# A change to a kernel

A Trainium2 kernel in raw Bass. Each change is traced through the code before it is run; then its result is given, and at the end why.

## The inputs

From the reference program:

~~~python
D_MODEL = 1024
BATCH = 1
SEQ = 512
DEPTH = 1
N_MIXERS = 2
RMS_EPS = 1e-6
MLA_HEADS = 8
QK_NOPE_DIM = 128
QK_ROPE_DIM = 64
V_HEAD_DIM = 128
Q_LORA_RANK = 384
KV_LORA_RANK = 256
ROPE_THETA = 10000.0
Q_BLOCK = 128
MLA_WIDTH = MLA_HEADS * V_HEAD_DIM
MLA_QK_DIM = QK_NOPE_DIM + QK_ROPE_DIM
MLA_IN_WIDTH = Q_LORA_RANK + KV_LORA_RANK + QK_ROPE_DIM + MLA_WIDTH
HYENA_WIDTH = D_MODEL
HYENA_ORDER = 2
SHORT_CONV = 3
POS_EMB_DIM = 33
POS_BANDS = (POS_EMB_DIM - 1) // 2
FILTER_HIDDEN = 64
N_DIRS = 2
DECAY_TARGET = 1e-2
FAST_DECAY_PCT = 0.3
SLOW_DECAY_PCT = 1.5
MIN_DECAY = math.log(DECAY_TARGET) / SLOW_DECAY_PCT
MAX_DECAY = math.log(DECAY_TARGET) / FAST_DECAY_PCT
FILTER_OUT_GAIN = 0.05
HYENA_IN_WIDTH = (HYENA_ORDER + 1) * HYENA_WIDTH + HYENA_WIDTH
GLA_HEADS = 4
GLA_DK = D_MODEL // 2
GLA_DV = D_MODEL
GLA_GATE_RANK = 16
GLA_TAU = 16.0
GLA_CHUNK = 64
DSA_HEADS = 8
DSA_HEAD_DIM = 128
DSA_LATENT = 256
IDX_HEADS = 8
IDX_DIM = 64
DSA_TOPK = 256
def setup_inputs(seed=0):
    out = dict(first_inputs(seed))
    for name, value in second_inputs(seed + 1).items():
        if name != "x":
            out[name + "_2"] = value
    return out
def setup_inputs(seed=0):
    import zlib
    import numpy as np
    out = dict(_drawn_inputs(seed))
    spreads = {}
    factors = {'l0_norm': 8.0,
     'l0_q_norm': 8.0,
     'l0_kv_norm': 8.0,
     'final_norm': 10.643,
     'gla_w_gate_up_2': 3.104,
     'gla_b_gate_2': 8.0,
     'gla_norm_g_2': 19.182,
     'dsa_kv_norm_g_2': 4.52,
     'norm2_g_2': 8.96}
    for name, (base, spread) in spreads.items():
        noise = np.random.default_rng([zlib.crc32(name.encode()), seed]).standard_normal(out[name].shape)
        drawn = base * np.exp(spread * noise) if base else spread * noise
        out[name] = __import__('jax').numpy.asarray(drawn.astype(out[name].dtype))
    for name, factor in factors.items():
        out[name] = (out[name] * factor).astype(out[name].dtype)
    return out
~~~

## The kernel

This version passes the check below. Parts that the changes do not touch are left out, as marked.

~~~python
from contextlib import ExitStack
import numpy as np
import concourse.bass as bass
from concourse import mybir
F32 = mybir.dt.float32
F32R = mybir.dt.float32r
U32 = mybir.dt.uint32
ALU = mybir.AluOpType
ACT = mybir.ActivationFunctionType
AXX = mybir.AxisListType.X
P = 128
T = 512
# ... lines 13 to 38 left out
NVEC = _at
# ... lines 40 to 53 left out
IT = {}
for _i, (_name, _k, _) in enumerate(PLAN):
    IT[_name, _k] = _i
SPLIT = [_i for _i, _item in enumerate(PLAN) if _item[0] != "w_ada"]
TURN = {_i: _n for _n, _i in enumerate(SPLIT)}
class Sig:
# ... lines 60 to 63 left out
    def of(self, step):
        self.n += self.by
        if self.counting:
            assert step not in self.at, step
            self.at[step] = self.n
        assert self.at[step] == self.n, step
        return self.sem
    def __getitem__(self, step):
        return self.sem, self.at.get(step, 1) if self.counting else self.at[step]
    def all(self):
        return self.sem, max(self.at.values(), default=0)
class Waits:
    def __init__(self, engine):
        self.engine, self.passed = engine, {}
    def wait_ge(self, *steps):
        for sem, value in steps:
            if self.passed.get(sem.name, 0) < value:
                self.passed[sem.name] = value
                self.engine.wait_ge(sem, value)
class Counted:
    def then_inc(self, sem, by=1):
        return self
    def matmul(self, *args, **kwargs):
        return self
    def wait_ge(self, *args):
        return self
# ... lines 90 to 94 left out
        self.free, self.of = free, {}
    def fill(self, q, step):
        b, emptied = self.free.pop(0)
        self.of[step] = b
        for sig, name in emptied:
            q.wait_ge(sig[name])
        return b
    def give(self, step, *emptied):
        self.free.append((self.of[step], emptied))
# ... lines 104 to 120 left out
    def __init__(self, base, n, first=0):
        self.base, self.n, self.first = base, n, first
# ... lines 123 to 125 left out
def build(nc, ins, out):
    ctx = ExitStack()
    with ctx:
# ... lines 129 to 139 left out
        vec = sb("vec", 128)
        ada = sb("ada", 48)
        mod = sb("mod", 16)
        stat = sb("stat", 32)
# ... lines 144 to 151 left out
        l0_banks, mla_banks, out_banks, gla_banks, sel_banks = (Banks(free) for _ in range(5))
# ... lines 153 to 158 left out
        def V(name, j):
            o, _ = VEC[name]
            return vec[:, o + j:o + j + 1]
        def AD(part, k):
            return ada[:, part * 8 + k:part * 8 + k + 1]
# ... lines 164 to 172 left out
        stat_a, stat_b, eps = stat[:, 0:16], stat[:, 16:32], stat[:, 29:30]
        in_x = [sig(f"in_x{i}", 16) for i in range(8)]
        in_vec, in_cst, in_rope, in_rel = (sig(n, 16) for n in ("in_vec", "in_cst", "in_rope", "in_rel"))
# ... lines 176 to 178 left out
        in_ada = [sig(f"in_ada{i}", 16) for i in range(3)]
# ... lines 180 to 186 left out
        pe_l0, act_l0, dve_l0, pool_l0 = (sig(n) for n in ("pe_l0", "act_l0", "dve_l0", "pool_l0"))
# ... lines 188 to 210 left out
        def by_half(i):
            name, k, _ = PLAN[i]
            return name not in ("l0_uq", "l0_ukv", "w_small") and not (name == "w_gla" and k % 3 == 1)
        def load_raw(e, q, i):
            name, k, _ = PLAN[i]
            if i >= NR:
                if i - NR in TURN:
                    q.wait_ge(act_hi[i - NR, 1], dve_lo[i - NR, 1])
                else:
                    q.wait_ge(dve_gla["ada", i - NR])
            e.dma_start(raw_at(i), ins[name] if k is None else ins[name][k]).then_inc(in_raw[i % NR].of(i), 16)
        def split_hi(e, q, i, halves=(0, 1)):
            (hi, _), src, n = hi_lo(i), raw_at(i), PLAN[i][2] // 2
            for half in halves:
                q.wait_ge(in_raw[i % NR][i], *before(i, half))
                s = slice(half * n, half * n + n)
                e.activation(hi[:, s], src[:, s], ACT.Copy).then_inc(act_hi.of((i, half)))
# ... lines 228 to 248 left out
        def square_sums(e, q, b, g, src, first):
            q.wait_ge(in_cst["cst"])
            for qt in range(NT):
                m = mul(e, b[:, 4 * g + qt:4 * g + qt + 1], src[:, qt * P:(qt + 1) * P], ones[:, 0:1],
                        first and qt == 0)
            return m
# ... lines 255 to 258 left out
        def root(e, q, dst, sums, n):
            q.wait_ge(dve_l0["eps"])
            return e.activation(dst, sums, ACT.Sqrt, bias=eps, scale=1.0 / n)
        def ready_root(e, q):
            q.wait_ge(in_cst["cst"])
            e.activation(stat[:, 30:31], ones[:, 0:1], ACT.Sqrt)
        def copy(e, dst, src):
            return e.activation(dst, src, ACT.Copy)
        loc = Local(L)
        cq, ckv, kpe, gate = loc(1536), loc(1024), loc(T), loc(4096)
        l0_dg, l0_tmp, l0_sum = loc(T), loc(4 * T), loc(T)
        silc = loc(1024)
# ... lines 271 to 280 stand in the diff
        def sync_l0(e, q):
            for k in range(8):
                e.dma_start(xt(k), ins["xT"][k * P:(k + 1) * P]).then_inc(in_x[k].of("x"), 16)
                if k == 3:
                    e.dma_start(raw[:, 1024:2048], ins["l0_in"][0][:, 1024:2048]).then_inc(in_raw[0].of(0), 16)
            e.dma_start(cst[:, 0:384], ins["consts"][:, 0:384]).then_inc(in_cst.of("cst"), 16)
            load_raw(e, q, 1)
            load_raw(e, q, 2)
            e.dma_start(rope, ins["rope"]).then_inc(in_rope.of("rope"), 16)
            e.dma_start(silc, ins["c_rows"]).then_inc(in_c.of("l0"), 16)
# ... lines 291 to 301 left out
        def load_ada(e, q, i):
            if i >= 3:
                q.wait_ge(dve_l0["ada", i - 3])
            e.dma_start(ada_w[i % 3], ins["w_ada"][i // 2][:, i % 2 * 1024:(i % 2 + 1) * 1024]
                        ).then_inc(in_ada[i % 3].of(i), 16)
        def tensor_l0(e, q):
            for ch in range(14):
                i = IT["l0_in", ch // 2]
                b = l0_banks.fill(q, ("in", ch))
                if ch == 0:
                    for c in range(2):
                        q.wait_ge(act_l0["first", c], dve_l0["first", c])
                        m = mm3(e, q, b, chunk(i, 0), X, x_ready, 8, range(4 * c, 4 * c + 4))
                    m.then_inc(pe_l0.of(("in", ch)))
                else:
                    project(e, q, b, i, ch % 2, X, x_ready).then_inc(pe_l0.of(("in", ch)))
                spent[i, ch % 2] = pe_l0, ("in", ch)
                l0_banks.give(("in", ch), (act_l0, "pe") if ch == 5 else (dve_l0, ("leave", ch)))
                if ch == 3:
                    b = l0_banks.fill(q, "x sum")
                    q.wait_ge(pool_l0["sum", 6])
                    square_sums(e, q, b, 0, l0_sum, True)
                    q.wait_ge(act_l0["square", 7])
                    square_sums(e, q, b, 0, l0_sq[0], False).then_inc(pe_l0.of("x sum"))
                    l0_banks.give("x sum", (act_l0, "x root"))
                if ch == 4:
                    b = l0_banks.fill(q, "x root")
# ... lines 329 to 340 stand in the diff
                    mul(e, b, swap, l0_pet, True, True).then_inc(pe_l0.of("swap"))
                    l0_banks.give("swap", (dve_l0, "swap"))
                if ch == 11:
                    for g in range(2):
                        b = l0_banks.fill(q, ("c root", g))
                        q.wait_ge(dve_l0["c recip"])
# ... lines 347 to 356 stand in the diff
                if k < 2:
                    (hi, _), o = hi_lo(0), slice(k * 512, (k + 1) * 512)
                    q.wait_ge(in_first[k]["quarter"])
                    copy(e, hi[:, o], raw[:, o]).then_inc(act_l0.of(("first", k)))
                if k == 5:
                    split_hi(e, q, 0, (1,))
            for k in range(8):
                if k >= 3:
                    q.wait_ge(pool_l0["sum", k - 2])
                e.activation(l0_sq[(k - 1) % 2] if k else l0_sum, xt(k), ACT.Square).then_inc(act_l0.of(("square", k)))
                if k in (2, 5):
                    split_hi(e, q, 1, (k // 3,))
            q.wait_ge(in_c["l0"])
            e.activation(silc, silc, ACT.Silu).then_inc(act_l0.of("silc"))
            for ch in range(14):
                if ch > 1:
                    split_hi(e, q, ch // 2 + 1, (ch % 2,))
                if ch == 3:
                    q.wait_ge(pe_l0["x sum"])
                    root(e, q, stat_a[:, 0:4], l0_banks.of["x sum"][:, 0:4], 1024).then_inc(act_l0.of("x root"))
                if ch == 4:
# ... lines 378 to 385 stand in the diff
                if ch == 7:
                    for n in range(2):
                        rows = slice(64 * n, 64 * n + 64)
# ... lines 389 to 395 stand in the diff
                if ch >= 6:
                    g = gate[:, (ch - 6) * T:(ch - 5) * T]
                    q.wait_ge(dve_l0["leave", ch])
                    e.activation(g, g, ACT.Silu).then_inc(act_l0.of(("gate", ch - 6)))
                if ch == 11:
                    for j in range(5):
                        q.wait_ge(dve_l0["c norm", j])
# ... lines 403 to 408 stand in the diff
                q.wait_ge(in_x[k]["x"], act_l0["x", k])
                hi, lo = X(k)
                e.scalar_tensor_tensor(lo, xt(k), V("l0_norm", k), F(hi), ALU.mult, ALU.subtract).then_inc(dve_l0.of(("x", k)))
                if k < 2:
                    (hi, lo), o = hi_lo(0), slice(k * 512, (k + 1) * 512)
                    q.wait_ge(act_l0["first", k], in_first[k]["quarter"])
                    e.tensor_tensor(lo[:, o], raw[:, o], F(hi[:, o]), ALU.subtract).then_inc(dve_l0.of(("first", k)))
# ... lines 416 to 418 left out
            for ch in range(14):
                if ch > 1:
                    split_lo(e, q, ch // 2 + 1, (ch % 2,))
                if ch == 3:
                    q.wait_ge(act_l0["x root"])
                    e.reciprocal(stat_a[:, 0:4], stat_a[:, 0:4]).then_inc(dve_l0.of("x recip"))
                if ch == 4:
                    q.wait_ge(act_l0["R"], in_rope["rope"])
                for j in (() if ch < 4 else range(5) if ch == 4 else (ch,)):
                    q.wait_ge(pe_l0["in", j])
                    b = l0_banks.of["in", j]
                    if j < 5:
                        e.tensor_tensor(latent(j), b, R, ALU.mult).then_inc(dve_l0.of(("leave", j)))
                    elif j == 5:
                        q.wait_ge(act_l0["pe"])
                        e.tensor_tensor(kpe, l0_pet, cosT, ALU.mult).then_inc(dve_l0.of(("leave", j)))
# ... lines 435 to 440 stand in the diff
                    q.wait_ge(dve_l0["swap"])
                    e.tensor_tensor(kpe, kpe, l0_dg2[:, 0:T], ALU.add).then_inc(dve_l0.of("k turned"))
                    q.wait_ge(dve_l0["k turned"])
                    e.tensor_tensor(kpe, kpe, R, ALU.mult).then_inc(dve_l0.of("kpe"))
                if ch == 7:
                    for j in range(2):
                        rows = slice(64 * j, 64 * j + 64)
                        hi, lo = KZ(j)
                        q.wait_ge(act_l0["kpe", j], dve_l0["kpe"], pool_l0["zeros"])
                        e.tensor_tensor(lo[rows], kpe[rows], F(hi[rows]), ALU.subtract).then_inc(dve_l0.of(("kpe", j)))
                if ch == 9:
                    q.wait_ge(act_l0["c root", 1])
                    e.reciprocal(stat_b[:, 0:8], stat_b[:, 0:8]).then_inc(dve_l0.of("c recip"))
                if ch == 11:
                    for j in range(5):
                        g = j // 3
                        gain = V("l0_kv_norm", j - 3) if g else V("l0_q_norm", j)
                        q.wait_ge(pe_l0["c root", g])
                        e.scalar_tensor_tensor(latent(j), latent(j), gain, l0_banks.of["c root", g], ALU.mult, ALU.mult
                                               ).then_inc(dve_l0.of(("c norm", j)))
                if ch == 12:
                    for j in range(5):
                        hi, lo = CQ(j)
# ... lines 464 to 474 stand in the diff
        def pool_l0_sums(e, q):
            e.memset(F(kz[:, :]), 0.0).then_inc(pool_l0.of("zeros"))
            for k in range(1, 7):
                q.wait_ge(act_l0["square", k], *([pool_l0["sum", k - 1]] if k > 1 else [act_l0["square", 0]]))
                e.tensor_tensor(l0_sum, l0_sum, l0_sq[(k - 1) % 2], ALU.add).then_inc(pool_l0.of(("sum", k)))
        loc = Local(L)
# ... lines 481 to 491 left out
        def c_ready(k):
            return act_l0["c", k], dve_l0["c", k]
        def kv_ready(k):
            return act_l0["c", 3 + k], dve_l0["c", 3 + k]
        def og_ready(k):
            return act_mla["og", k], dve_mla["og", k]
        def load_ahead(e, q, first, last):
            for i in range(first, last + 1):
# ... lines 500 to 502 left out
        def tensor_mla(e, q):
# ... lines 504 to 567 left out
            q.wait_ge(act_l0["kpe", 1], dve_l0["kpe", 1])
# ... lines 569 to 587 left out
        def scalar_mla(e, q):
            def head(hd):
                if hd % 2 == 0:
# ... lines 591 to 593 left out
                    copy(e, qraw, mla_banks.of["qp", hd]).then_inc(act_mla.of(("qp", hd)))
                for what, at in (("q", QN), ("k", KN)):
# ... lines 596 to 598 left out
                    copy(e, at(0)[0], mla_banks.of[what, hd]).then_inc(act_mla.of((what, hd)))
                if hd % 2 == 0:
                    q.wait_ge(dve_mla["q turned", hd])
                    copy(e, QP(0)[0], qp).then_inc(act_mla.of(("q turned", hd)))
# ... lines 603 to 609 left out
            def soften(hd):
                for qt in range(NT):
# ... lines 612 to 615 left out
                    e.activation(mla_p[qt][hd % 2], mla_banks.of["s", hd, qt], ACT.Exp, bias=st[:, 1:2], scale=mla_scale,
                                 accum_out=st[:, 2:3]).then_inc(act_mla.of(("exp", hd, qt)))
            def finish(hd):
                q.wait_ge(dve_mla["o", hd])
                copy(e, Y0(hd)[0], og).then_inc(act_mla.of(("og", hd)))
            q.wait_ge(pe_l0.all(), dve_l0.all())
# ... lines 622 to 640 left out
        def vector_mla(e, q):
            def head(hd):
# ... lines 643 to 654 left out
                if hd % 2 == 0:
# ... lines 656 to 660 left out
                    e.tensor_tensor(qp, qp, rtmp, ALU.add).then_inc(dve_mla.of(("q turned", hd)))
# ... lines 662 to 704 left out
            q.wait_ge(pe_l0.all(), act_l0.all())
# ... lines 706 to 734 left out
        def sync_out(e, q):
            load_ahead(e, q, 20, 22)
            q.wait_ge(dve_mla.all())
            e.dma_start(cst[:, 256:NCONST], ins["consts"][:, 384:128 + NCONST]).then_inc(in_rel.of("rel"), 16)
        def tensor_out(e, q):
# ... lines 740 to 749 left out
            for g in range(2):
# ... lines 751 to 753 left out
                q.wait_ge(act_out["square", 14 + g])
                square_sums(e, q, b, 0, out_part[2 + g], False).then_inc(pe_out.of(("sum", g)))
# ... lines 756 to 759 left out
        def scalar_out(e, q):
            q.wait_ge(pe_mla.all(), dve_mla.all())
            ready_root(e, q)
            q.wait_ge(dve_out["gain and eps"])
            e.activation(gain_eps, gain_eps, ACT.Sqrt).then_inc(act_out.of("gain"))
            q.wait_ge(act_out["gain"])
            for m in range(8):
# ... lines 767 to 771 left out
                for g in range(2):
# ... lines 773 to 775 left out
                    e.activation(square_at(n), xt(m), ACT.Square, scale=1.0 if g else gain_eps[:, m:m + 1]
                                 ).then_inc(act_out.of(("square", n)))
            q.wait_ge(pe_out["sum", 0])
            e.activation(stat_a[:, 0:4], out_banks.of["norm", 0][:, 0:4], ACT.Sqrt, bias=eps_squared, scale=1.0 / 1024
                         ).then_inc(act_out.of(("root", 0)))
            q.wait_ge(pe_out["sum", 1])
            root(e, q, stat_a[:, 4:8], out_banks.of["norm", 1][:, 0:4], 1024).then_inc(act_out.of(("root", 1)))
# ... lines 783 to 806 left out
        def vector_out(e, q):
            q.wait_ge(pe_mla.all(), act_mla.all())
            e.memset(eps_squared, EPS * EPS).then_inc(dve_out.of("eps squared"))
            e.tensor_tensor(gain_eps, n_vec["final_norm"], n_vec["final_norm"], ALU.mult).then_inc(dve_out.of("gain squared"))
            q.wait_ge(dve_out["gain squared"])
            e.tensor_scalar(gain_eps, gain_eps, EPS, None, ALU.add).then_inc(dve_out.of("gain and eps"))
            for m in range(8):
# ... lines 814 to 816 left out
                e.tensor_tensor(xt(m), xt(m), out_banks.of["out", m], ALU.add).then_inc(dve_out.of(("x2", m)))
            split_lo(e, q, IT["w_gla", 0], (0,))
            q.wait_ge(dve_l0["ada bias"])
# ... lines 820 to 823 left out
            for g in range(2):
                q.wait_ge(act_out["root", g])
# ... lines 826 to 829 left out
        def pool_out_sums(e, q):
            for n in range(2, 14):
                g = n % 2
                q.wait_ge(act_out["square", n], pool_out["sum", n - 2] if n >= 4 else act_out["square", g])
                e.tensor_tensor(out_sum[g], out_sum[g], square_at(n), ALU.add).then_inc(pool_out.of(("sum", n)))
# ... lines 835 to 849 left out
        def sync_gla(e, q):
            load_ahead(e, q, 23, 23)
            e.dma_start(wgu[64:80, :], ins["gate_up"]).then_inc(in_gate_up.of("gate_up"), 16)
# ... lines 853 to 855 left out
            e.dma_start(gla_silc, ins["c_rows"]).then_inc(in_c.of("gla"), 16)
            load_ahead(e, q, 24, 51)
        def gla_sums(e, q, h):
            b = gla_banks.fill(q, ("norm", h))
            q.wait_ge(dve_gla["squares", h])
            square_sums(e, q, b, 0, gla_sets[h % 2][5][:, 0:T], True).then_inc(pe_gla.of(("sum", h)))
        def gla_root(e, q, h):
            q.wait_ge(dve_gla["recip", h])
            spread(e, q, gla_banks.of["norm", h], (stat_a, stat_b)[h % 2], 0).then_inc(pe_gla.of(("root", h)))
            gla_banks.give(("norm", h), (dve_gla, ("normed", h, 1)))
        def act_gla_root(e, q, h):
            q.wait_ge(pe_gla["sum", h])
            root(e, q, (stat_a, stat_b)[h % 2][:, 0:4], gla_banks.of["norm", h][:, 0:4], 256).then_inc(act_gla.of(("root", h)))
        def act_gla_first(e, q, h):
            for half in range(2):
                q.wait_ge(dve_gla["normed", h, half])
                copy(e, Y(2 * h + half)[0], gla_sets[h % 2][(4, 2)[half]]).then_inc(act_gla.of(("y", 2 * h + half)))
        def dve_gla_recip(e, q, h):
            st = (stat_a, stat_b)[h % 2]
            q.wait_ge(act_gla["root", h])
            e.reciprocal(st[:, 0:4], st[:, 0:4]).then_inc(dve_gla.of(("recip", h)))
        def dve_gla_ada(e, q, i):
            w = raw_at(i)
            q.wait_ge(in_raw[i % NR][i], act_gla["silc"])
            for n in range(2):
                at = 2 * PLAN[i][1] + n
                m = e.scalar_tensor_tensor(w[:, n * 1024:(n + 1) * 1024], w[:, n * 1024:(n + 1) * 1024], 1.0, gla_silc,
                                           ALU.mult, ALU.mult, accum_out=ada[:, at:at + 1])
            m.then_inc(dve_gla.of(("ada", i)))
        def dve_gla_normed(e, q, h):
            q.wait_ge(pe_gla["root", h])
            for half in range(2):
                g = gla_sets[h % 2][(4, 2)[half]]
                q.wait_ge(dve_gla["gated", h, half])
                e.scalar_tensor_tensor(g, g, V("gla_norm_g_2", 2 * h + half), gla_banks.of["norm", h], ALU.mult, ALU.mult
                                       ).then_inc(dve_gla.of(("normed", h, half)))
# ... lines 892 to 896 left out
        def tensor_gla(e, q):
            i, j = IT["w_small", None], IT["w_gla", 0]
# ... lines 899 to 916 left out
            def first(h):
                i = IT["w_gla", 3 * h]
                for c, name in ((0, "q"), (1, "k")):
# ... lines 920 to 924 left out
                    if h >= 2:
                        (gla_root if c else gla_sums)(e, q, h - 2)
# ... lines 927 to 945 left out
            def mix(h):
                E1, E2, E3, kd, ke, vtok = gla_sets[h % 2]
                atv = gla_at[h % 2].rearrange("p (t q) -> p t q", t=4)
                i = IT["w_gla", 3 * h + 2]
# ... lines 950 to 952 left out
                    m = e.transpose(b[:, c * P:(c + 1) * P], E3[:, c * P:(c + 1) * P], ident)
                m.then_inc(pe_gla.of(("ke", h)))
                gla_banks.give(("ke", h), (act_gla, ("ke", h)))
                b = gla_banks.fill(q, ("at", h))
                for c in range(4):
                    s = slice(c * P, (c + 1) * P)
# ... lines 959 to 971 stand in the diff
                for c in range(7):
                    o = 256 * (c // 2 % 2)
                    rows = slice(64 * (c % 2), 64 * (c % 2) + 64)
                    mul(e, gla_banks.of["u", h, c % 2 + 2 * (c // 4)][:, o:o + 256], ke[rows, (c // 2) * P:(c // 2 + 1) * P],
                        vtok[rows, (c // 2) * 256:(c // 2 + 1) * 256], o == 0).then_inc(pe_gla.of(("u", h, c)))
                for n in range(4):
# ... lines 978 to 983 stand in the diff
                    b = gla_banks.fill(q, ("o", h, half))
                    q.wait_ge(pool_gla["at", h])
                    for c in range(4):
                        mul(e, b[:, c * P:(c + 1) * P], vtok[:, c * 256 + half * P:c * 256 + (half + 1) * P], atv[:, c, :],
                            c == 0)
                    for c in range(1, 8):
# ... lines 990 to 995 left out
            for what, h in GLA_STEPS:
                if what == "project":
                    first(h)
                else:
                    mix(h)
        def scalar_gla(e, q):
            split_hi(e, q, IT["w_gla", 0], (1,))
            q.wait_ge(pe_gla["small"])
            copy(e, glow[64:96, :], gla_banks.of["small"][64:96, :]).then_inc(act_gla.of("glow"))
            copy(e, ik[0:64, :], gla_banks.of["small"][0:64, :]).then_inc(act_gla.of("ik"))
            split_hi(e, q, IT["w_gla", 0] + 1)
# ... lines 1007 to 1011 left out
            e.activation(gla_silc, gla_silc, ACT.Silu).then_inc(act_gla.of("silc"))
            def first(h):
                E1, E2, E3, kd, ke, vtok = gla_sets[h % 2]
                if h > 0:
                    split_hi(e, q, IT["w_gla", 3 * h] + 1)
                if h >= 2:
                    act_gla_root(e, q, h - 2)
                    act_gla_first(e, q, h - 2)
                split_hi(e, q, IT["w_gla", 3 * h] + 4)
# ... lines 1021 to 1029 left out
                q.wait_ge(dve_gla["to end", h])
                e.activation(E3, E3, ACT.Exp, scale=1.0 / 16).then_inc(act_gla.of(("end", h)))
                for half in range(2):
                    q.wait_ge(pe_gla["v", h, half])
                    copy(e, vtok[:, half * T:(half + 1) * T], gla_banks.of["v", h, half]).then_inc(act_gla.of(("v", h, half)))
            def mix(h):
                E1, E2, E3, kd, ke, vtok = gla_sets[h % 2]
                atv = gla_at[h % 2].rearrange("p (t q) -> p t q", t=4)
                q.wait_ge(pe_gla["ke", h])
                copy(e, ke, gla_banks.of["ke", h]).then_inc(act_gla.of(("ke", h)))
                q.wait_ge(pe_gla["at", h], pool_gla["zeros"])
                if h >= 2:
                    q.wait_ge(pe_gla["o", h - 2, 1])
                bv = gla_banks.of["at", h].rearrange("p (t q) -> p t q", t=4)
# ... lines 1044 to 1057 stand in the diff
                                 ).then_inc(act_gla.of(("square", h, half)))
                ready_root(e, q)
            for what, h in GLA_STEPS:
                if what == "project":
                    first(h)
                else:
                    mix(h)
        def vector_gla(e, q):
            q.wait_ge(in_rel["rel"])
            def first(h):
                E1, E2, E3, kd, ke, vtok = gla_sets[h % 2]
                split_lo(e, q, IT["w_gla", 3 * h] + 1)
# ... lines 1070 to 1074 left out
                dve_gla_ada(e, q, IT["w_gla", 3 * h] + 2)
                if h >= 2:
                    dve_gla_recip(e, q, h - 2)
                dve_gla_ada(e, q, IT["w_gla", 3 * h] + 3)
                if h >= 2:
                    dve_gla_normed(e, q, h - 2)
                q.wait_ge(pe_gla["z", h])
                e.tensor_scalar(E2, gla_banks.of["z", h], V("gla_b_gate_2", h), None, ALU.add).then_inc(dve_gla.of(("z", h)))
                split_lo(e, q, IT["w_gla", 3 * h] + 4)
# ... lines 1084 to 1090 left out
                e.tensor_tensor_scan(la, reset, E2, 0.0, ALU.mult, ALU.add).then_inc(dve_gla.of(("la", h)))
                q.wait_ge(dve_gla["la", h])
                e.tensor_tensor(E3.rearrange("p (c i) -> p c i", c=8), la_c[:, :, 63:64].broadcast_to([P, 8, 64]), la_c,
                                ALU.subtract).then_inc(dve_gla.of(("to end", h)))
                q.wait_ge(act_gla["decay", h], pe_gla["q", h])
                e.scalar_tensor_tensor(kd, gla_banks.of["q", h], 128.0 ** -0.5, E1, ALU.mult, ALU.mult
                                       ).then_inc(dve_gla.of(("kd", h)))
                q.wait_ge(act_gla["grow", h], pe_gla["k", h])
                e.tensor_tensor(E2, gla_banks.of["k", h], E2, ALU.mult).then_inc(dve_gla.of(("k inverse", h)))
                q.wait_ge(act_gla["end", h])
# ... lines 1101 to 1112 stand in the diff
                e.tensor_copy(S[0], gla_banks.of["u", h, 0][:, 0:256]).then_inc(dve_gla.of(("state", h, 0)))
                for c in range(1, 7):
                    o = 256 * (c // 2 % 2)
                    q.wait_ge(dve_gla["state", h, c - 1])
                    e.scalar_tensor_tensor(S[c], S[c - 1], E1[:, c * 64 + 63:c * 64 + 64],
# ... lines 1118 to 1123 stand in the diff
                    g = (ke, E3)[half]
                    q.wait_ge(act_gla["square", h, half], act_gla["r", h, half])
                    e.tensor_tensor(g, gla_banks.of["o", h, half], g, ALU.mult).then_inc(dve_gla.of(("gated", h, half)))
                e.tensor_tensor(vtok[:, 0:T], vtok[:, 0:T], vtok[:, T:2 * T], ALU.add).then_inc(dve_gla.of(("squares", h)))
            for what, h in GLA_STEPS:
                if what == "project":
                    first(h)
# ... lines 1131 to 1153 left out
        def load_uk(e, q, hd):
            if hd >= 2:
                q.wait_ge(pe_dsa["v", hd - 2])
            e.dma_start(uks[hd % 2], ins["w_ukuv"][hd]).then_inc(in_uk[hd % 2].of(hd), 16)
# ... lines 1158 to 1163 left out
        def tensor_sel(e, q):
            for c in range(4):
# ... lines 1166 to 1168 left out
                if c < 2:
                    (gla_root if c else gla_sums)(e, q, 3)
# ... lines 1171 to 1186 left out
            for qt in range(NT - 1, 0, -1):
# ... lines 1188 to 1194 left out
                if qt == 3:
                    b = sel_banks.fill(q, "norm")
                    for c in range(2):
                        q.wait_ge(act_sel["square", c])
                        m = square_sums(e, q, b, 0, sel_tmp[:, c * T:(c + 1) * T], c == 0)
                    m.then_inc(pe_sel.of("sum"))
                elif qt == 2:
                    q.wait_ge(dve_sel["recip"])
                    spread(e, q, sel_banks.of["norm"], stat_a, 0).then_inc(pe_sel.of("root"))
# ... lines 1204 to 1210 left out
        def scalar_sel(e, q):
            for c in range(4):
                if c % 2 == 0:
                    split_hi(e, q, IT["w_iq", c // 2] + 1)
                if c == 0:
                    act_gla_root(e, q, 3)
                if c == 2:
                    act_gla_first(e, q, 3)
                q.wait_ge(pe_sel["iq", c], dve_gla["y", 5])
                copy(e, iq[:, c * T:(c + 1) * T], sel_banks.of["iq", c]).then_inc(act_sel.of(("iq", c)))
            split_hi(e, q, IT["w_dkv", 0] + 1)
            for c in range(2):
                q.wait_ge(pe_sel["ck", c])
                copy(e, ck[:, c * T:(c + 1) * T], sel_banks.of["ck", c]).then_inc(act_sel.of(("ck", c)))
            q.wait_ge(dve_gla["y", 7])
            for c in range(2):
                q.wait_ge(act_sel["ck", c])
                e.activation(sel_tmp[:, c * T:(c + 1) * T], ck[:, c * T:(c + 1) * T], ACT.Square
                             ).then_inc(act_sel.of(("square", c)))
            for j, (qt, hh) in enumerate((qt, hh) for qt in (3, 2, 1) for hh in range(8)):
                n = (qt + 1) * P
                if j == 8:
                    ready_root(e, q)
                    q.wait_ge(pe_sel["sum"])
                    root(e, q, stat_a[:, 0:4], sel_banks.of["norm"][:, 0:4], 256).then_inc(act_sel.of("root"))
# ... lines 1236 to 1243 left out
            for n in range(4):
                split_hi(e, q, IT["w_za", n] + 1)
# ... lines 1246 to 1250 left out
                split_hi(e, q, IT["w_ba", n] + 1)
        def vector_sel(e, q):
# ... lines 1253 to 1259 left out
            for qt in (3, 2, 1):
                n, acc = (qt + 1) * P, mask[qt]
                for hh in range(8):
# ... lines 1263 to 1267 left out
                    else:
                        q.wait_ge(dve_sel["index", qt, hh - 1])
                        e.scalar_tensor_tensor(acc, r, w, acc, ALU.mult, ALU.add).then_inc(dve_sel.of(("index", qt, hh)))
                if qt == 3:
                    q.wait_ge(act_sel["root"])
                    e.reciprocal(stat_a[:, 0:4], stat_a[:, 0:4]).then_inc(dve_sel.of("recip"))
                if qt == 2:
                    q.wait_ge(pe_sel["root"])
# ... lines 1276 to 1399 left out
        def scalar_dsa(e, q):
            def head(hd):
# ... lines 1402 to 1406 left out
                copy(e, qd[:, c * T:(c + 1) * T], dsa_banks.of["q", hd]).then_inc(act_dsa.of(("q", hd)))
                for n, name in enumerate("kv"):
# ... lines 1409 to 1411 left out
                    copy(e, k[:, n * T:(n + 1) * T], dsa_banks.of[name, hd]).then_inc(act_dsa.of((name, hd)))
# ... lines 1413 to 1427 left out
            def finish(hd):
                q.wait_ge(pe_dsa["o", hd])
                copy(e, Y(hd)[0], dsa_banks.of["o", hd]).then_inc(act_dsa.of(("y", hd)))
# ... lines 1431 to 1445 left out
        def vector_dsa(e, q):
# ... lines 1447 to 1455 left out
            def soften(hd):
                for qt in range(NT):
# ... lines 1458 to 1461 left out
                    e.scalar_tensor_tensor(p, dsa_banks.of["s", hd, qt][:, 0:n], dsa_scale * 2.0 ** hd, mask[qt],
                                           ALU.mult, ALU.add).then_inc(dve_dsa.of(("s", hd, qt)))
# ... lines 1464 to 1494 left out
            q.wait_ge(dve_gla["ada", IT["w_ada", 23]])
            e.tensor_tensor(ada[:, 16:48], ada[:, 16:48], vec[:, o + 16:o + 48], ALU.add).then_inc(dve_dsa.of("ada bias"))
# ... lines 1497 to 1508 left out
        def sync_mix(e, q):
            load_ahead(e, q, 67, 78)
            e.dma_start(skT[:, :], ins["skT"]).then_inc(in_keys.of("keys"), 16)
        def tensor_mix(e, q):
# ... lines 1513 to 1527 left out
            first = [pq_banks.fill(q, ("q", 0, c)) for c in range(2)]
            q.wait_ge(*[s[i, c] for s in (act_hi, dve_lo) for c in range(2)])
            def rows(ks):
                for k in ks:
                    for c in range(2):
                        m = mm3(e, q, first[c], chunk(i, c), Y, plain_ready, 8, (k,))
# ... lines 1534 to 1539 left out
            square_sums(e, q, b, 0, mix_sum, True)
            q.wait_ge(act_mix["square", 7])
            square_sums(e, q, b, 0, mix_sq[0], False).then_inc(pe_mix.of("sum"))
            mix_banks.give("sum", (act_mix, "root"))
# ... lines 1544 to 1557 left out
        def scalar_mix(e, q):
            q.wait_ge(pe_dsa.all(), dve_dsa.all())
            for m in range(8):
                if m > 1:
                    split_hi(e, q, IT["w_zb", m // 2] + 1, (m % 2,))
                q.wait_ge(pe_dsa["zb", m] if m < 2 else pe_mix["zb", m])
                e.activation(G[:, m * T:(m + 1) * T], mix_banks.of["zb", m], ACT.Sigmoid).then_inc(act_mix.of(("zb", m)))
            for m in range(8):
                split_hi(e, q, IT["w_bb", m // 2] + 1, (m % 2,))
                q.wait_ge(dve_mix["ym sum", m], pe_mix["zb", 7])
                copy(e, X(m)[0], YM[:, m * T:(m + 1) * T]).then_inc(act_mix.of(("ym", m)))
            for m in range(8):
                split_hi(e, q, IT["w_out", m // 2] + 1, (m % 2,))
                if m == 7:
                    split_hi(e, q, IT["w_pq", 1], (0,))
# ... lines 1573 to 1575 left out
                e.activation(mix_sq[(m - 1) % 3] if m else mix_sum, xt(m), ACT.Square).then_inc(act_mix.of(("square", m)))
# ... lines 1577 to 1580 left out
            root(e, q, stat_a[:, 0:4], mix_banks.of["sum"][:, 0:4], 1024).then_inc(act_mix.of("root"))
            split_hi(e, q, IT["w_pq", 1], (1,))
            q.wait_ge(pe_mix["R"], dve_mix["ym sum", 7])
            copy(e, R_here, mix_banks.of["R"]).then_inc(act_mix.of("R"))
            modulate_act(e, q, act_mix, dve_mix, 3, pe_mix["out", 7], mix_last)
        def vector_mix(e, q):
# ... lines 1587 to 1589 left out
            for m in range(8):
# ... lines 1591 to 1595 left out
                e.tensor_tensor(y, y, g, ALU.add).then_inc(dve_mix.of(("ym sum", m)))
# ... lines 1597 to 1599 left out
            q.wait_ge(dve_dsa["ada bias"])
            e.scalar_tensor_tensor(mod[:, 0:8], ada[:, 32:40], 1.0, n_vec["norm2_g_2"], ALU.add, ALU.mult
# ... lines 1602 to 1607 left out
            def shifted(ks):
                i = IT["w_pq", 0]
                w = raw_at(i).rearrange("p (c k d) -> p k c d", c=2, k=8)
                dst = shift_sum.rearrange("p (c d) -> p c d", c=2)
                for k in ks:
                    q.wait_ge(in_raw[i % NR][i])
                    if k == 0:
                        e.tensor_scalar(dst, w[:, k], AD(3, k), None, ALU.mult).then_inc(dve_mix.of(("shift sum", k)))
                    else:
                        q.wait_ge(dve_mix["shift sum", k - 1])
# ... lines 1618 to 1625 stand in the diff
                q.wait_ge(pe_mix["out", m])
                e.scalar_tensor_tensor(xt(m), mix_banks.of["out", m], AD(2, m), xt(m), ALU.mult, ALU.add
                                       ).then_inc(dve_mix.of(("x3", m)))
            plain(7)
            split_lo(e, q, IT["w_pq", 1], (0,))
            q.wait_ge(act_mix["root"])
# ... lines 1632 to 1635 left out
        def pool_mix_sums(e, q):
            q.wait_ge(pe_dsa.all(), dve_dsa.all())
            for m in range(1, 7):
                q.wait_ge(act_mix["square", m], pool_mix["sum", m - 1] if m > 1 else act_mix["square", 0])
                e.tensor_tensor(mix_sum, mix_sum, mix_sq[(m - 1) % 3], ALU.add).then_inc(pool_mix.of(("sum", m)))
# ... lines 1641 to 1723 left out
        def scalar_pq(e, q):
            q.wait_ge(dve_mix.all(), pool_mix.all(), pe_pq["h", 7])
            for n in range(2):
                copy(e, h_tok[:, n * T:(n + 1) * T], pq_banks.of["h", n]).then_inc(act_pq.of(("h", n)))
# ... lines 1728 to 1731 left out
            for h in range(1, 8):
                for c in range(2):
                    split_hi(e, q, IT["w_pq", h] + 1, (c,))
# ... lines 1735 to 1737 left out
                    copy(e, pq_q[h % 2][:, c * T:(c + 1) * T], pq_banks.of["q", h, c]).then_inc(act_pq.of(("q", h, c)))
# ... lines 1739 to 1742 left out
        def copy_scores(e, q, h, c):
# ... lines 1744 to 1746 left out
            copy(e, pq_s[h % 2][:, c * T:(c + 1) * T], pq_banks.of["s", h, c]).then_inc(act_pq.of(("s", h, c)))
# ... lines 1748 to 1819 left out
        def act_spread(e, q):
            def leave(t0):
# ... lines 1822 to 1845 left out
        def dve_spread(e, q):
            for t0 in SPREADS:
                q.wait_ge(act_u["first", t0 // P], act_u["second", t0 // P])
# ... lines 1849 to 1856 left out
        def dve_choose(e, q):
# ... lines 1858 to 1872 left out
            for n, qt in enumerate(BLOCKS):
# ... lines 1874 to 1876 left out
                e.tensor_tensor(cand_h[:, :, 0:48].rearrange("p h (i j) -> p h i j", i=3),
                                va[:, :, 0:3].unsqueeze(3).broadcast_to([P, 8, 3, 16]),
                                vb.unsqueeze(2).broadcast_to([P, 8, 3, 16]), ALU.add).then_inc(dve_u.of(("rows", qt)))
# ... lines 1880 to 1904 left out
                e.tensor_tensor(bits[:, 0:P], bits[:, 0:P], bits[:, P:2 * P], ALU.add).then_inc(dve_u.of(("column", qt)))
                yield
                for s, (name, at, table, compare) in enumerate((("first", fi, C("starts"), ALU.is_ge),
                                                                ("second", bits, iota[:, 0:16], ALU.is_equal))):
                    dst = f_row if qt == ND and s == 0 else fg
                    for part in range(4):
                        hs = slice(32 * part, 32 * part + 32)
                        q.wait_ge(dve_u["column", qt])
                        if part or s:
                            q.wait_ge(dve_u[(name, qt, part - 1) if part else ("first", qt)])
# ... lines 1915 to 1921 left out
                        if qt < ND and s:
                            q.wait_ge(pe_u["first", qt])
# ... lines 1924 to 1930 left out
                if qt == ND:
                    q.wait_ge(dve_u["second", qt])
                    e.scalar_tensor_tensor(row_at, f_row, float(P), fg, ALU.mult, ALU.add).then_inc(dve_u.of("row at"))
# ... lines 1934 to 1940 left out
                e.tensor_reduce(tot[:, 0:8], fv, AXX, ALU.add).then_inc(dve_u.of(("total", qt)))
# ... lines 1942 to 1963 left out
        def dve_rows(e, q):
# ... lines 1965 to 1975 left out
            for n in range(P):
# ... lines 1977 to 1981 left out
                else:
                    q.wait_ge(dve_row[P + n - 1])
                    e.scalar_tensor_tensor(y_tok, t, a, y_tok, ALU.mult, ALU.add).then_inc(dve_row.of(P + n))
# ... lines 1985 to 2084 left out
        def act_gated(e, q, g):
            h = h_ring[g % RING]
            for n in range(4):
# ... lines 2088 to 2090 left out
                copy(e, a_at(g, n, 0), h[:, n * TD:(n + 1) * TD]).then_inc(act_v.of(("a", g, n)))
# ... lines 2092 to 2108 left out
        def sync_v(e, q):
            for g in range(NG):
# ... lines 2111 to 2113 left out
                if g == 0:
                    e.dma_start(norm_row, ins["norm_row"]).then_inc(in_norm.of("row"), 16)
# ... lines 2116 to 2124 left out
        def tensor_v(e, q):
# ... lines 2126 to 2137 left out
            for g in range(NG - 1):
# ... lines 2139 to 2150 left out
                if 9 <= g < 11:
                    b = v_banks.fill(q, ("gate row", g - 9))
                    spread(e, q, b, ada, 40 + 4 * (g - 9)).then_inc(pe_v.of(("gate row", g - 9)))
# ... lines 2154 to 2160 left out
        def scalar_v(e, q):
            for g in range(NG):
# ... lines 2163 to 2165 left out
                for m in range(8):
# ... lines 2167 to 2174 left out
                    if m == 3 and 10 <= g < 12:
                        s = slice(512 * (g - 10), 512 * (g - 9))
                        q.wait_ge(pe_v["gate row", g - 10], dve_row[P - 1])
                        copy(e, gate_row[:, s], v_banks.of["gate row", g - 10]).then_inc(act_v.of(("gate row", g - 10)))
# ... lines 2179 to 2334 left out
def layouts(inputs):
# ... lines 2336 to 2344 left out
    vecs = []
# ... lines 2346 to 2380 left out
    ch = []
# ... lines 2382 to 2411 left out
~~~

## The check

Each version is built for the chip and then run in the instruction-level simulator with its race detector on. The run must end, and the outputs must be finite and agree with the reference within bounds. A version can fail by a data race, a semaphore race, a deadlock, NaN or inf, wrong values, a read of memory that it has not written, or a refusal by the build. The simulator fills memory that was never written with NaN and refuses most reads of bytes that still belong to an earlier tile. The race detector takes semaphore waits and drains, with what follows from them, as order. Queue order serves between TensorE's matmuls and transposes, except in the row-tile case below; on another engine it does not order a compute instruction's write after an earlier compute instruction's read, whatever the distance. It also counts as data races, when nothing orders them, two engines on one PSUM bank and 32-partition quadrant, reads included; two matmuls from different row tiles of one tiling mode into one bank and quadrant; and two Pool instructions in which different Q7 cores both read or both write the same 16 partitions, the cores being counted from each operand's start partition. A wait on an engine's compute instruction covers its earlier compute instructions. Most reads of SBUF or PSUM bytes last written under another tensor's name are refused, padding included.

## Change 1, to the kernel above

~~~diff
--- before.py
+++ after.py
@@ -271,10 +271,12 @@
         ada_w = [loc(1024) for _ in range(3)]
         l0_sq = [l0_tmp[:, 0:T], l0_tmp[:, T:2 * T]]
         R, l0_dg2, l0_pet = l0_dg, l0_tmp[:, 2 * T:4 * T], l0_sum
+        def c_square(j):
+            return l0_sq[1] if j in (1, 2, 4) else l0_sq[0] if j == 0 else l0_tmp[:, 3 * T:4 * T]
         def latent(j):
             return cq[:, j * T:(j + 1) * T] if j < 3 else ckv[:, (j - 3) * T:(j - 2) * T]
         def ada_now(ch):
-            first = (0, 0, 0, 1, 2, 4, 6, 8, 10, 12, 14, 14, 14, 15, 16)
+            first = (0, 0, 0, 1, 2, 4, 6, 8, 10, 12, 14, 14, 14, 14, 14)
             return range(first[ch], first[ch + 1])
         def x_ready(k):
             return act_l0["x", k], dve_l0["x", k]
@@ -329,12 +331,13 @@
                     q.wait_ge(dve_l0["x recip"])
                     spread(e, q, b, stat_a, 0).then_inc(pe_l0.of("x root"))
                     l0_banks.give("x root", (act_l0, "R"))
-                for j in (0, 1) if ch == 5 else (ch - 4,) if 6 <= ch < 9 else ():
-                    b = l0_banks.fill(q, "c sum") if j == 0 else l0_banks.of["c sum"]
-                    q.wait_ge(act_l0["c square", j])
-                    square_sums(e, q, b, j // 3, l0_sq[j % 2], j == 0).then_inc(pe_l0.of(("c sum", j)))
-                    if j == 4:
-                        l0_banks.give("c sum", (act_l0, ("c root", 1)))
+                if ch == 8:
+                    b = l0_banks.fill(q, "c sum")
+                    for g, j in ((0, 2), (1, 4)):
+                        q.wait_ge(dve_l0["c squares", j])
+                        m = square_sums(e, q, b, g, c_square(3 * g), g == 0)
+                    m.then_inc(pe_l0.of("c sum"))
+                    l0_banks.give("c sum", (act_l0, ("c root", 1)))
                 if ch == 6:
                     b = l0_banks.fill(q, "swap")
                     q.wait_ge(act_l0["pe"])
@@ -347,10 +350,13 @@
                         spread(e, q, b, stat_b, 4 * g).then_inc(pe_l0.of(("c root", g)))
                         l0_banks.give(("c root", g), (dve_l0, ("c norm", 2 + 2 * g)))
         def scalar_l0(e, q):
-            e.dma_start(vec[:, 0:NVEC], ins["vecs"]).then_inc(in_vec.of("vec"), 16)
             for c in range(2):
                 e.dma_start(raw[:, c * 512:(c + 1) * 512], ins["l0_in"][0][:, c * 512:(c + 1) * 512]
                             ).then_inc(in_first[c].of("quarter"), 16)
+                if c == 0:
+                    e.dma_start(vec[:, 0:NVEC], ins["vecs"]).then_inc(in_vec.of("vec"), 16)
+            q.wait_ge(dve_l0["eps"])
+            copy(e, stat[:, 31:32], eps)
             for k in range(8):
                 q.wait_ge(in_vec["vec"], in_x[k]["x"])
                 e.activation(X(k)[0], xt(k), ACT.Copy, scale=V("l0_norm", k)).then_inc(act_l0.of(("x", k)))
@@ -378,8 +384,10 @@
                     q.wait_ge(pe_l0["x root"])
                     copy(e, R, l0_banks.of["x root"]).then_inc(act_l0.of("R"))
                 for j in (0, 1) if ch == 4 else (ch - 3,) if 5 <= ch < 8 else ():
-                    q.wait_ge(dve_l0["leave", j], pe_l0["c sum", j - 2] if j >= 2 else pe_l0["x sum"])
-                    e.activation(l0_sq[j % 2], latent(j), ACT.Square).then_inc(act_l0.of(("c square", j)))
+                    q.wait_ge(dve_l0["leave", j], pe_l0["x sum"])
+                    if j in (2, 4):
+                        q.wait_ge(dve_l0["c squares", j // 2])
+                    e.activation(c_square(j), latent(j), ACT.Square).then_inc(act_l0.of(("c square", j)))
                 if ch == 5:
                     q.wait_ge(pe_l0["in", 5])
                     copy(e, l0_pet, l0_banks.of["in", 5]).then_inc(act_l0.of("pe"))
@@ -389,7 +397,7 @@
                         q.wait_ge(dve_l0["kpe"], pool_l0["zeros"])
                         copy(e, KZ(n)[0][rows], kpe[rows]).then_inc(act_l0.of(("kpe", n)))
                 if ch == 9:
-                    q.wait_ge(pe_l0["c sum", 4])
+                    q.wait_ge(pe_l0["c sum"])
                     for g, n in enumerate((384, 256)):
                         s = slice(4 * g, 4 * g + 4)
                         root(e, q, stat_b[:, s], l0_banks.of["c sum"][:, s], n).then_inc(act_l0.of(("c root", g)))
@@ -403,6 +411,11 @@
                         copy(e, CQ(j)[0], latent(j)).then_inc(act_l0.of(("c", j)))
             split_hi(e, q, 8)
         def vector_l0(e, q):
+            def ada_row(i):
+                w = ada_w[i % 3]
+                q.wait_ge(in_ada[i % 3][i], act_l0["silc"])
+                e.scalar_tensor_tensor(w, w, 1.0, silc, ALU.mult, ALU.mult, accum_out=ada[:, i:i + 1]
+                                       ).then_inc(dve_l0.of(("ada", i)))
             e.memset(eps, EPS).then_inc(dve_l0.of("eps"))
             q.wait_ge(in_vec["vec"])
             for k in range(8):
@@ -435,6 +448,12 @@
                     else:
                         e.tensor_tensor(gate[:, (j - 6) * T:(j - 5) * T], b, R, ALU.mult
                                         ).then_inc(dve_l0.of(("leave", j)))
+                for j in {5: (1,), 6: (2,), 8: (4,)}.get(ch, ()):
+                    to = c_square(j // 3 * 3)
+                    q.wait_ge(act_l0["c square", j])
+                    if j == 2:
+                        q.wait_ge(dve_l0["c squares", 1])
+                    e.tensor_tensor(to, to, c_square(j), ALU.add).then_inc(dve_l0.of(("c squares", j)))
                 if ch == 6:
                     q.wait_ge(pe_l0["swap"])
                     e.tensor_tensor(l0_dg2[:, 0:T], l0_banks.of["swap"], sinT, ALU.mult).then_inc(dve_l0.of("swap"))
@@ -464,11 +483,10 @@
                         q.wait_ge(act_l0["c", j], dve_l0["c norm", j])
                         e.tensor_tensor(lo, latent(j), F(hi), ALU.subtract).then_inc(dve_l0.of(("c", j)))
                 for i in ada_now(ch):
-                    w = ada_w[i % 3]
-                    q.wait_ge(in_ada[i % 3][i], act_l0["silc"])
-                    e.scalar_tensor_tensor(w, w, 1.0, silc, ALU.mult, ALU.mult, accum_out=ada[:, i:i + 1]
-                                           ).then_inc(dve_l0.of(("ada", i)))
+                    ada_row(i)
             split_lo(e, q, 8)
+            for i in (14, 15):
+                ada_row(i)
             o, _ = VEC["b_ada_2"]
             q.wait_ge(dve_l0["ada", 15])
             e.tensor_tensor(ada[:, 0:16], ada[:, 0:16], vec[:, o:o + 16], ALU.add).then_inc(dve_l0.of("ada bias"))
@@ -959,13 +977,11 @@
                     m = mul(e, b[:, s], E2[:, s], kd[:, s], c == 0)
                 m.then_inc(pe_gla.of(("at", h)))
                 gla_banks.give(("at", h), (act_gla, ("at", h, 1)))
-                if h == 3:
-                    gla_sums(e, q, 2)
                 b = gla_banks.fill(q, ("r", h, 0))
                 project(e, q, b, i, 0, X, xm_ready).then_inc(pe_gla.of(("r", h, 0)))
                 gla_banks.give(("r", h, 0), (act_gla, ("r", h, 0)))
                 if h == 3:
-                    gla_root(e, q, 2)
+                    gla_sums(e, q, 2)
                 q.wait_ge(act_gla["ke", h], act_gla["v", h, 1])
                 for n in range(4):
                     gla_banks.fill(q, ("u", h, n))
@@ -978,6 +994,8 @@
                     gla_banks.give(("u", h, n), (dve_gla, ("state", h, 6)))
                 b = gla_banks.fill(q, ("r", h, 1))
                 project(e, q, b, i, 1, X, xm_ready).then_inc(pe_gla.of(("r", h, 1)))
+                if h == 3:
+                    gla_root(e, q, 2)
                 gla_banks.give(("r", h, 1), (act_gla, ("r", h, 1)))
                 spent[i, 0], spent[i, 1] = (pe_gla, ("r", h, 0)), (pe_gla, ("r", h, 1))
                 for half in range(2):
@@ -1044,14 +1062,14 @@
                 for n in range(2):
                     s = slice(64 * n, 64 * n + 64)
                     copy(e, atv[s, :, s], bv[s, :, s]).then_inc(act_gla.of(("at", h, n)))
+                split_hi(e, q, IT["w_gla", 3 * h + 2] + 3)
                 if h == 3:
                     act_gla_root(e, q, 2)
-                split_hi(e, q, IT["w_gla", 3 * h + 2] + 3)
-                if h == 3:
-                    act_gla_first(e, q, 2)
                 for n, dst in ((0, ke), (1, E3)):
                     q.wait_ge(pe_gla["r", h, n], pe_gla["u", h, 6])
                     e.activation(dst, gla_banks.of["r", h, n], ACT.Silu).then_inc(act_gla.of(("r", h, n)))
+                if h == 3:
+                    act_gla_first(e, q, 2)
                 for half in range(2):
                     q.wait_ge(pe_gla["o", h, 1])
                     e.activation(vtok[:, half * T:(half + 1) * T], gla_banks.of["o", h, half], ACT.Square
@@ -1101,12 +1119,10 @@
                 e.tensor_tensor(E3, gla_banks.of["k", h], E3, ALU.mult).then_inc(dve_gla.of(("k end", h)))
             def mix(h):
                 E1, E2, E3, kd, ke, vtok = gla_sets[h % 2]
-                if h == 3:
-                    dve_gla_recip(e, q, 2)
                 split_lo(e, q, IT["w_gla", 3 * h + 2] + 3)
                 dve_gla_ada(e, q, IT["w_gla", 3 * h + 2] + 1)
                 if h == 3:
-                    dve_gla_normed(e, q, 2)
+                    dve_gla_recip(e, q, 2)
                 q.wait_ge(pe_gla["u", h, 6])
                 if h > 0:
                     q.wait_ge(pe_gla["o", h - 1, 1])
@@ -1118,6 +1134,7 @@
                                            gla_banks.of["u", h, c % 2 + 2 * (c // 4)][:, o:o + 256], ALU.mult, ALU.add
                                            ).then_inc(dve_gla.of(("state", h, c)))
                 if h == 3:
+                    dve_gla_normed(e, q, 2)
                     dve_gla_second(e, q, 2)
                 dve_gla_ada(e, q, IT["w_gla", 3 * h + 2] + 2)
                 for half in range(2):
@@ -1618,8 +1635,8 @@
                         e.scalar_tensor_tensor(dst, w[:, k], AD(3, k), dst, ALU.mult, ALU.add
                                                ).then_inc(dve_mix.of(("shift sum", k)))
             for m in range(8):
-                if m == 6:
-                    shifted(range(8))
+                if m >= 4:
+                    shifted(range(*((0, 3), (3, 6), (6, 8), (8, 8))[m - 4]))
                 split_lo(e, q, IT["w_out", m // 2] + 1, (m % 2,))
                 if m > 0:
                     plain(m - 1)
~~~

### Trace

1. Hunks in order.
- `c_square(j)`: j=0 is `l0_sq[0]`, j=1,2,4 are `l0_sq[1]`, j=3 is `l0_tmp[:, 3T:4T]`, the upper half of `l0_dg2`. `ada_now` drops rows 14 and 15.
- `tensor_l0`: five "c sum" groups become two at ch 8, waiting on `dve_l0["c squares", 2]` and 4; one signal `pe_l0 "c sum"`.
- `scalar_l0`: the `vec` DMA moves between the quarter DMAs; new `copy(e, stat[:, 31:32], eps)` without a signal.
- Squares go to `c_square(j)` with new waits; "c root" waits on `pe_l0["c sum"]`.
- `vector_l0`: `ada_row` helper, adds "c squares" 1, 2, 4 at ch 5, 6, 8; rows 14, 15 after `split_lo(e, q, 8)`.
- GLA `mix`, h=3: sums, root, recip, normed and first of head 2 move later on PE, ACT and DVE.
- `vector_mix`: `shifted` is spread over m = 4..7.

2. New copy. It reads `eps` = `stat[:, 29:30]` after `dve_l0["eps"]`, which vector's first instruction raises. It writes column 31, which is `stat_b[:, 15]`. `vector_mla` waits on `act_l0.all()`, which covers this earlier ACT instruction. An fp32 SBUF copy is legal on ACT. The `vec` DMA keeps its semaphore and readers still wait `in_vec["vec"]`.

3. Squares on ACT, by hand.
- ch 4, j=0: writes `l0_sq[0]`. Its last reader is PE "x sum", and `pe_l0["x sum"]` is waited.
- ch 4, j=1: writes `l0_sq[1]`. Pool "sum" 6 read it, and "x sum" waited `pool_l0["sum", 6]`.
- ch 5, j=2: overwrites `l0_sq[1]` after `dve_l0["c squares", 1]` (2//2=1), the add that read it.
- ch 6, j=3: writes `l0_tmp[:, 3T:4T]`. The printed swap code uses only `l0_dg2[:, 0:T]` = 2T..3T, so these are disjoint. `spread` is left out, so whether it uses the upper half is not shown.
- ch 7, j=4: overwrites `l0_sq[1]` after `dve_l0["c squares", 2]` (4//2=2).
Each write after read has its semaphore.

4. Adds on DVE. ch 5: `to = c_square(0)`, waits `act_l0["c square", 1]`, which covers square 0. ch 6: j=2, same `to`, waits square 2 and its own "c squares" 1. ch 8: j=4, `4//3*3 = 3`, `to = c_square(3)`, waits square 4, which covers square 3. Both inputs start at partition 0. Sums are q: squares 0+1+2 (384 rows) and kv: 3+4 (256 rows), matching `(384, 256)`.

5. PE at ch 8. g=0 reads `c_square(0)` after "c squares" 2 into columns 0:4, first flag on qt 0 only. g=1 reads `c_square(3)` after "c squares" 4 into columns 4:8 with no first flag. The Trainium skill, "PSUM — Partial Sum Buffer", states that the first flag clears the written-bits of the whole bank and later matmuls on disjoint columns overwrite; that holds for all eight columns. ACT reads the bank only after `pe_l0["c sum"]` on the last matmul.

6. Is there a cycle in layer 0? ACT j=2 (ch 5) needs DVE ch 5's add, which follows `split_lo(3, half 1)` and "leave" 5. Those need ACT's `split_hi` at the head of ch 5 and `act_l0["pe"]`. In `scalar_l0` the order at ch 5 is:
- `for j in ... (ch - 3,) if 5 <= ch < 8`: j=2, `q.wait_ge(dve_l0["c squares", j // 2])`;
- afterwards `if ch == 5:` `copy(e, l0_pet, l0_banks.of["in", 5]).then_inc(act_l0.of("pe"))`.
In `vector_l0` at ch 5:
- the leave loop runs j=5: `q.wait_ge(act_l0["pe"])` before `e.tensor_tensor(kpe, l0_pet, cosT, ...)`;
- the new loop `{5: (1,), ...}` comes after that loop and only then raises `("c squares", 1)`.

7. Closing the loop of step 6 with counts. Let "R" be value n of `act_l0`. Square 0 gives n+1, square 1 gives n+2, square 2 would give n+3, "pe" n+4 (`split_hi` signals on `act_hi`). ACT stands at n+2 in front of square 2, waiting for `dve_l0` to reach "c squares" 1. On `dve_l0`, ch 4 raises leaves 0..4 and "ada" 2, 3; ch 5 raises "leave" 5, then "c squares" 1. DVE stands before "leave" 5 waiting for `act_l0` ≥ n+4. Waits block each engine's instruction stream, so neither count can advance. In the passing code square 2 waited on `pe_l0["c sum", 0]`, which needed only "in" 5 and `act_l0["c square", 0]`, so ACT reached "pe". The new wait goes through DVE's queue behind the wait on "pe". Nothing else increments either semaphore. This is a cycle on every schedule. PE also stalls, at `q.wait_ge(act_l0["pe"])` before the swap at ch 6.

8. Does the build stop earlier? `Sig.of` asserts unique steps: "c squares" 1, 2, 4, "c sum" and "ada" 14, 15 are each raised once. Every waited key exists: "c squares" 1, 2, 4. `Banks.fill` for "c sum" moves from ch 5 to ch 8, which shortens the time the bank is held; the give names `("c root", 1)` as before. `spent` and bank lists are Python bookkeeping with no cycle search in the printed lines, and the kernel is raw Bass, so the hang appears in the run.

9. Anything met before the hang? The new accesses up to ch 5 are the column-31 copy, the moved DMA and squares 0 and 1, closed in steps 2 and 3. `ada_now` is unchanged through ch 11.

10. Rows 14, 15. `ada_row(14)` uses slot 2 and `ada_row(15)` slot 0, each waiting `in_ada[i % 3][i]`; `load_ada` waits "ada" 11 and 12. "ada bias" waits `dve_l0["ada", 15]`. This lies past the hang.

11. GLA, h=3. PE order: r0, sums(2), u, r1, root(2), o. ACT: root(2) waits "sum" 2; Silu waits u 6; first(2) waits "normed". DVE: recip(2) waits ACT root; states wait u 6; normed waits PE root. PE root waits recip, which precedes the state loop, and the chain runs forward. The "norm" bank is now held across four u fills and r1, six banks; the free list at that point is left out. None of it is reached.

12. `shifted`: ranges (0,3), (3,6), (6,8), (8,8) cover k = 0..7 once, each k>0 waiting "shift sum" k-1, and each waiting `in_raw`. Whether the load of `w_pq` 0 can complete by m=4 depends on `load_ahead`, partly left out; also past the hang.

13. Weighing. The ACT–DVE cycle at ch 5 of layer 0 (square 2 waits "c squares" 1, which sits behind DVE's wait on "pe", which ACT raises after square 2) is certain on every schedule and comes before all GLA and mix changes. No race or illegal operand was found ahead of it. The run is expected to stop in a deadlock there.

Verdict before the run: it deadlocks (chance of passing: 2 in 100).

### Result

The version deadlocked.

~~~text
DeadlockException: Deadlock detected!
simulate(): machine quiescent with 26 timeline(s) still parked — deadlock:
  core 0 I-11773: parked on SemWait { wait: SyncWait { sync_type: semaphore, id: 143, ant_name: Some("dve_l0"), wait_mode: sem_ge_imm, wait_value: Some(23), wait_reg: None }, receive_overhead_ns: 8 }
  core 0 I-14728: parked on SemWait { wait: SyncWait { sync_type: semaphore, id: 142, ant_name: Some("act_l0"), wait_mode: sem_ge_imm, wait_value: Some(25), wait_reg: None }, receive_overhead_ns: 7 }
[cut]
~~~

## Trying a fix

Steps 6 and 7 found this fault. On `dve_l0`, 23 is "c squares" 1, awaited by ACT before square 2. On `act_l0`, 25 is "pe", awaited before "leave" 5. The repair tried here lets ACT raise "pe" before it waits for that add. The message is cut after two parked instructions.

~~~diff
--- before.py
+++ after.py
@@ -384,4 +384,7 @@
                     q.wait_ge(pe_l0["x root"])
                     copy(e, R, l0_banks.of["x root"]).then_inc(act_l0.of("R"))
+                if ch == 5:
+                    q.wait_ge(pe_l0["in", 5])
+                    copy(e, l0_pet, l0_banks.of["in", 5]).then_inc(act_l0.of("pe"))
                 for j in (0, 1) if ch == 4 else (ch - 3,) if 5 <= ch < 8 else ():
                     q.wait_ge(dve_l0["leave", j], pe_l0["x sum"])
@@ -389,7 +392,4 @@
                         q.wait_ge(dve_l0["c squares", j // 2])
                     e.activation(c_square(j), latent(j), ACT.Square).then_inc(act_l0.of(("c square", j)))
-                if ch == 5:
-                    q.wait_ge(pe_l0["in", 5])
-                    copy(e, l0_pet, l0_banks.of["in", 5]).then_inc(act_l0.of("pe"))
                 if ch == 7:
                     for n in range(2):
~~~

ACT now needs only PE "in" 5 to raise "pe", which becomes `act_l0` 24. DVE then raises "leave" 5 and "c squares" 1, and ACT makes square 2 as 25. The copy overwrites `l0_sum` after `pe_l0["x sum"]`, already awaited at ch 3. The later squares, "c sum" and roots chain forward. The main risk is hidden behind the hang: left-out bank lists in GLA, and what `shift_sum` overlaps when it is first written at m = 4. Chance of passing: 75 in 100.

The patched version passed the check.

The run confirms that this order of the two blocks ends the deadlock; the GLA and `shifted` hunks passed only together with the rest, and the patched version was not run on a chip. The patch cures the fault and keeps the change. Square 2 now also stands behind `pe_l0["in", 5]`. "Needs only PE "in" 5" is too narrow: `split_hi(e, q, ch // 2 + 1, (ch % 2,))` stands ahead too.

## Why change 1 failed

The rule comes from the code: a wait holds back everything after it on that engine. Before the change ScalarE had the same order, but square 2 waited on `pe_l0["c sum", 0]`, and PE's own wait on "pe" came only at ch 6. A chip would hang too (not run): the Trainium skill, "Debugging Trainium Hangs", names unsatisfiable semaphore waits as a cause.

The trace in hindsight. The forecast was right, and by the real cause. Steps 6 and 7 decided it by setting the two queues side by side at ch 5.

Steps 3 (`spread` and the upper half of `l0_dg2`), 8 (no cycle search in the build), 11 (the GLA free list) and 12 (`load_ahead`) rested on left-out lines. The message comes from `simulate()`, so the build went through. The patched version keeps `c_square(3)`, the GLA reordering and the spread `shifted`, which settles those doubts for the check alone. The trace named no second fault, and the run showed none.

To carry over. When a change moves a wait in raw Bass from one producer engine to another, list the waits that stand in front of the new producer on its own queue. Check that none of them needs, directly or through another engine, a signal that the waiting engine raises after the new wait.
